# A change to a kernel

A Trainium2 kernel in Tile. Each change is traced through the code before it is run; then its result is given, and at the end why.

## The inputs

From the reference program:

~~~python
D_MODEL = 1024
BATCH = 1
SEQ = 256
DEPTH = 2
SSD_HEADS = 16
SSD_HEAD_DIM = 64
D_SSD = SSD_HEADS * SSD_HEAD_DIM
SSD_GROUPS = 2
SSD_STATE = 128
SSD_CONV = 4
SSD_CHUNK = 256
CONV_DIM = D_SSD + 2 * SSD_GROUPS * SSD_STATE
ATT_HEADS = 8
ATT_HEAD_DIM = 128
D_ATT = ATT_HEADS * ATT_HEAD_DIM
IDX_HEADS = 8
IDX_HEAD_DIM = 64
TOPK_MAX = 256
Q_BLOCK = 128
ROPE_THETA = 500000.0
ATT_ROPE_DIM = ATT_HEAD_DIM // 4
IDX_ROPE_DIM = IDX_HEAD_DIM // 4
D_MIX = D_SSD + D_ATT
D_FF = 2816
EPS = 1e-6
MIX_SPLITS = (D_SSD, CONV_DIM, SSD_HEADS, D_ATT, D_ATT, D_ATT,
              IDX_HEADS * IDX_HEAD_DIM, IDX_HEAD_DIM, IDX_HEADS)
SPLIT_POINTS = tuple(int(p) for p in np.cumsum(MIX_SPLITS)[:-1])
D_IN_PROJ = sum(MIX_SPLITS)
kernel_name = 'hybrid_ssd_dsa_macaron'
_drawn_inputs = setup_inputs
def setup_inputs(seed: int = 0) -> dict:
    key = jax.random.key(seed)
    ks = jax.random.split(key, 20)
    f32 = jnp.float32
    def dense(k, shape, fan_in):
        return jax.random.normal(k, shape, f32) * fan_in ** -0.5
    def gain(k, shape):
        return 1.0 + 0.02 * jax.random.normal(k, shape, f32)
    x = jax.random.normal(ks[0], (BATCH, SEQ, D_MODEL), f32)
    offset = jax.random.randint(ks[1], (BATCH, 1), 0, 1024, dtype=jnp.int32)
    positions = (offset + jnp.arange(SEQ, dtype=jnp.int32)[None, :]).astype(jnp.int32)
    dt0 = jnp.exp(jax.random.uniform(ks[10], (DEPTH, SSD_HEADS), f32,
                                     minval=math.log(1e-3), maxval=math.log(1e-1)))
    dt_bias = dt0 + jnp.log(-jnp.expm1(-dt0))
    a_log = jnp.log(jax.random.uniform(ks[11], (DEPTH, SSD_HEADS), f32, minval=1.0, maxval=16.0))
    return {
        'x': x,
        'positions': positions,
        'norm_ffn1': gain(ks[2], (DEPTH, D_MODEL)),
        'w_ffn1_in': dense(ks[3], (DEPTH, D_MODEL, 2 * D_FF), D_MODEL),
        'w_ffn1_out': dense(ks[4], (DEPTH, D_FF, D_MODEL), D_FF),
        'norm_mix': gain(ks[5], (DEPTH, D_MODEL)),
        'w_mix_in': dense(ks[6], (DEPTH, D_MODEL, D_IN_PROJ), D_MODEL),
        'conv_w': dense(ks[7], (DEPTH, SSD_CONV, CONV_DIM), SSD_CONV),
        'conv_b': 0.02 * jax.random.normal(ks[8], (DEPTH, CONV_DIM), f32),
        'dt_bias': dt_bias,
        'a_log': a_log,
        'd_skip': 1.0 + 0.1 * jax.random.normal(ks[9], (DEPTH, SSD_HEADS), f32),
        'ssd_norm': gain(ks[12], (DEPTH, D_SSD)),
        'w_mix_out': dense(ks[13], (DEPTH, D_MIX, D_MODEL), D_MIX),
        'norm_ffn2': gain(ks[14], (DEPTH, D_MODEL)),
        'w_ffn2_in': dense(ks[15], (DEPTH, D_MODEL, 2 * D_FF), D_MODEL),
        'w_ffn2_out': dense(ks[16], (DEPTH, D_FF, D_MODEL), D_FF),
        'final_norm': gain(ks[17], (D_MODEL,)),
    }
def setup_inputs(seed=0):
    import zlib
    import numpy as np
    out = dict(_drawn_inputs(seed))
    spreads = {}
    factors = {'ssd_norm': 3.013, 'norm_ffn2': 4.445, 'final_norm': 2.87}
    for name, (base, spread) in spreads.items():
        noise = np.random.default_rng([zlib.crc32(name.encode()), seed]).standard_normal(out[name].shape)
        drawn = base * np.exp(spread * noise) if base else spread * noise
        out[name] = jnp.asarray(drawn.astype(out[name].dtype))
    for name, factor in factors.items():
        out[name] = (out[name] * factor).astype(out[name].dtype)
    return out
~~~

## The kernel

This version passes the check below. Parts that the changes do not touch are left out, as marked.

~~~python
from contextlib import ExitStack
import concourse.bass as bass
import concourse.tile as tile
from concourse import mybir
from concourse._compat import with_exitstack
from concourse.masks import make_identity
F32 = mybir.dt.float32
FR = mybir.dt.float32r
I32 = mybir.dt.int32
AF = mybir.ActivationFunctionType
ALU = mybir.AluOpType
AX = mybir.AxisListType
P = 128
D = 1024
L = 256
NT = L // P
DEPTH = 2
DFF = 2816
KD = D // P
H_SSD = 16
HD_SSD = 64
G_SSD = 2
D_SSD = 1024
H_ATT = 8
TOPK = 64
C_Z, C_XBC, C_DT, C_Q, C_K, C_V, C_QI, C_KI, C_WI, C_END = (
    0, 1024, 2560, 2576, 3600, 4624, 5648, 6160, 6224, 6232)
EPS = 1e-6
NEG = -1.0e30
TAKEN = -2.0e30
TWO_PI = 6.283185307179586
def _pieces12(value, n):
    import numpy as np
    parts, rest = [], float(value)
    for i in range(n):
        p = np.float32(rest)
        if i < n - 1:
            p = (p.view(np.uint32) & np.uint32(0xFFFFF000)).view(np.float32)
        parts.append(float(p))
        rest -= float(p)
    return parts
@with_exitstack
def hybrid_kernel(
# ... lines 44 to 48 left out
):
    nc = tc.nc
    PSUM = bass.MemoryType.PSUM
    const = ctx.enter_context(tc.tile_pool(name="const", bufs=1))
    wraw = ctx.enter_context(tc.tile_pool(name="wraw", bufs=3))
    whl = ctx.enter_context(tc.tile_pool(name="whl", bufs=3))
    tT = ctx.enter_context(tc.tile_pool(name="tT", bufs=32))
    small = ctx.enter_context(tc.tile_pool(name="small", bufs=2))
    s1 = ctx.enter_context(tc.tile_pool(name="s1", bufs=5))
    mm = ctx.enter_context(tc.tile_pool(name="mm", bufs=2, space=PSUM))
    ac = ctx.enter_context(tc.tile_pool(name="ac", bufs=2, space=PSUM))
    sd = ctx.enter_context(tc.tile_pool(name="sd", bufs=2, space=PSUM))
    tp = ctx.enter_context(tc.tile_pool(name="tp", bufs=2, space=PSUM))
    def bank(pool):
        return pool.tile([P, 512], F32, name=pool.name, tag=pool.name)
    turns, strict = [0], [False]
    def pin(ins):
        return tc.keep_in_program_order(ins) if strict[0] else ins
    def main_bank(wide):
        turns[0] += 1
        return bank(ac if wide and turns[0] % 4 >= 2 else mm)
    def row1k(dtype=F32):
        return s1.tile([P, 256], dtype, name="s1k", tag="s1k")
    def ttile():
        return tT.tile([P, L], FR, name="tT", tag="tT")
    def bc(ap, shape, axis):
        return ap.unsqueeze(axis).to_broadcast(shape)
    class Stream:
        LOADS, BLOCKS = 3, 3
        def __init__(self):
            self.plan, self.raws, self.ready = [], [], []
            self.loaded = self.split = self.freed = 0
        def load(self):
            while self.loaded < min(self.split + self.LOADS, len(self.plan)):
                n, pieces = self.plan[self.loaded]
                raw = wraw.tile([P, 2048], F32, name="raw", tag="raw")
                for dst, src in pieces(raw):
                    nc.sync.dma_start(dst, src)
                self.raws.append(raw)
                self.loaded += 1
        def ahead(self, most=99):
            while most and self.split < min(self.freed + self.BLOCKS, len(self.plan)):
                self.load()
                n, raw = self.plan[self.split][0], self.raws.pop(0)
                hi = whl.tile([P, 2048], FR, name="whi", tag="whi")
                lo = whl.tile([P, 2048], FR, name="wlo", tag="wlo")
                pin(nc.scalar.copy(hi[:, :n], raw[:, :n]))
                pin(nc.vector.tensor_sub(lo[:, :n], raw[:, :n], hi[:, :n].bitcast(F32)))
                self.ready.append((hi, lo))
                self.split += 1
                most -= 1
        def take(self):
            return self.ready.pop(0)
        def done(self):
            self.freed += 1
            self.ahead()
    class Flow:
        def __init__(self):
            self.put_off, self.side = [], []
        def defer(self, fn, units=1):
            self.put_off.append((units, fn))
        def step(self):
            while self.side:
                gen = self.side.pop(0)
                try:
                    next(gen)
                except StopIteration:
                    continue
                self.side.append(gen)
                return True
            return False
        def unit(self, steps=1):
            put_off, self.put_off = self.put_off, []
            for units, fn in put_off:
                if units > 1:
                    self.put_off.append((units - 1, fn))
                else:
                    fn()
            for _ in range(steps):
                self.step()
        def until(self, ready):
            while not ready():
                if not self.step():
                    self.unit(0)
    stream, flow = Stream(), Flow()
    def three(ps, xhl, t, whi, wlo, first, last):
        xh, xl = (v[:, t * P:(t + 1) * P] for v in xhl)
        nc.tensor.matmul(ps, xh, whi, start=first, stop=False)
        nc.tensor.matmul(ps, xh, wlo, start=False, stop=False)
        nc.tensor.matmul(ps, xl, whi, start=False, stop=last)
    HALVES = ((0, 4), (4, 8))
    FIRST = ((0, 1), (1, 2), (2, 4), (4, 6), (6, 8))
    MIX_COLS = {
        "idx0": [(C_QI, 300)],
        "idx1": [(C_QI + 300, C_END - C_QI - 300), (C_DT, H_SSD)],
    }
    for name, c0 in (("z", C_Z), ("q", C_Q), ("k", C_K), ("v", C_V)):
        for n in range(2):
            MIX_COLS[f"{name}{n}"] = [(c0 + 512 * n, 512)]
    MIX_ORDER = ["idx0", "idx1", 8, "z0", 10, 0, "z1", 2, 4, "q0", 6, "q1", "k0", "k1", "v0", "v1"]
    X_BEFORE = {0: [(0, 0)], 1: [(1, 0)], 2: [], 4: [(0, 1), (1, 1)], 6: []}
    def plan_ffn(w_in, w_out, first):
        wv = w_in.rearrange("(k p) (u n) -> p k u n", p=P, u=2)
        for g in range(DFF // 256):
            for k0, k1 in FIRST if first and g == 0 else HALVES:
                def pieces(raw, g=g, k0=k0, k1=k1):
                    if first and g == 0:
                        for t, c in X_BEFORE[k0]:
                            nc.sync.dma_start(h_res[:, t, c * 512:(c + 1) * 512],
                                              x[0, t * P:(t + 1) * P, c * 512:(c + 1) * 512])
                    v = raw[:, :512 * (k1 - k0)].rearrange("p (k u n) -> p k u n", k=k1 - k0, u=2)
                    if k1 == k0 + 1:
                        return [(v[:, 0], wv[:, k0, :, g * 256:(g + 1) * 256])]
                    return [(v[:, :, u, :], wv[:, k0:k1, u, g * 256:(g + 1) * 256]) for u in range(2)]
                stream.plan.append((512 * (k1 - k0), pieces))
        plan_out(w_out)
    def plan_out(w):
        wv = w.rearrange("(k p) n -> p k n", p=P)
        for j in range(w.shape[0] // 256):
            stream.plan.append((2048, lambda raw, j=j: [(raw.rearrange("p (k n) -> p k n", k=2),
                                                         wv[:, 2 * j:2 * j + 2, :])]))
    def plan_mix(w_in, w_out):
        wm = w_in.rearrange("(k p) n -> p k n", p=P)
        for what in MIX_ORDER:
            if isinstance(what, int):
                c0 = C_XBC + what * P
                stream.plan.append((2048, lambda raw, c0=c0: [(raw.rearrange("p (k n) -> p k n", k=KD),
                                                               wm[:, :, c0:c0 + 256])]))
                continue
            cols = MIX_COLS[what]
            n = sum(c for _, c in cols)
            for k0, k1 in HALVES:
                def pieces(raw, cols=cols, n=n, k0=k0, k1=k1):
                    v = raw[:, :4 * n].rearrange("p (k n) -> p k n", k=4)
                    o, got = 0, []
                    for c0, c in cols:
                        got.append((v[:, :, o:o + c], wm[:, k0:k1, c0:c0 + c]))
                        o += c
                    return got
                stream.plan.append((4 * n, pieces))
        plan_out(w_out)
    for l in range(DEPTH):
        plan_ffn(w_ffn1_in[l], w_ffn1_out[l], l == 0)
        plan_mix(w_mix_in[l], w_mix_out[l])
        plan_ffn(w_ffn2_in[l], w_ffn2_out[l], False)
    def project(norm, n, wide=True):
        hl = []
        for t in range(NT):
            ps = main_bank(wide)[:, :n]
            for i, (k0, k1) in enumerate(HALVES):
                if t == 0:
                    hl.append(stream.take())
                for k in range(k0, k1):
                    hi, lo = (v[:, (k - k0) * n:(k - k0 + 1) * n] for v in hl[i])
                    three(ps, norm.xT[k], t, hi, lo, k == 0, k == KD - 1)
                if t == NT - 1:
                    stream.done()
                if i == 0:
                    flow.step()
            yield t, ps
    def project_first(norm, n):
        pss = [main_bank(True)[:, :n] for _ in range(NT)]
        for k0, k1 in FIRST:
            hl = stream.take()
            for k in range(k0, k1):
                hi, lo = (v[:, (k - k0) * n:(k - k0 + 1) * n] for v in hl)
                for t in range(NT):
                    three(pss[t], norm.xT[k], t, hi, lo, k == 0, k == KD - 1)
            stream.done()
        yield from enumerate(pss)
    h_res = const.tile([P, NT, D], F32, name="h_res")
    ident = const.tile([P, P], F32, name="ident")
    make_identity(nc, ident)
    rows0 = const.tile([8, P], F32, name="rows0")
    nc.sync.dma_start(rows0, norm_ffn1[0].rearrange("(k p) -> k p", p=P))
    gains0 = const.tile([P, 8], F32, name="gains0")
    mhalf = const.tile([P, 1], F32, name="mhalf")
    nc.gpsimd.memset(mhalf, -0.5)
    ones = const.tile([P, P], F32, name="ones")
    nc.gpsimd.memset(ones, 1.0)
    mask01 = const.tile([P, L], F32, name="mask01")
    nc.gpsimd.memset(mask01, 1.0)
    nc.gpsimd.affine_select(out=mask01[:, :P], in_=mask01[:, :P], compare_op=ALU.is_ge, fill=0.0,
                            base=0, pattern=[[1, P]], channel_multiplier=-1)
    triu = mask01[:, :P]
    causneg = const.tile([P, L], F32, name="causneg")
    nc.gpsimd.memset(causneg, 0.0)
    nc.gpsimd.affine_select(out=causneg[:, P:], in_=causneg[:, P:], compare_op=ALU.is_ge, fill=NEG,
                            base=0, pattern=[[-1, P]], channel_multiplier=1)
    pick_f = const.tile([64, H_SSD], F32, name="pick_f")
    nc.gpsimd.memset(pick_f, 0.0)
    for base in (0, 32):
        nc.gpsimd.affine_select(out=pick_f, in_=pick_f, compare_op=ALU.not_equal, fill=1.0,
                                base=-base, pattern=[[-1, H_SSD]], channel_multiplier=1)
    pick = const.tile([64, H_SSD], FR, name="pick")
    c2s = []
    for l in range(DEPTH):
        c2 = const.tile([P, NT, 64], F32, name=f"c2_{l}")
        nc.gpsimd.memset(c2, 0.0)
        c2s.append(c2)
    gains = const.tile([P, 64], F32, name="gains")
    convs = const.tile([P, 120], F32, name="convs")
    heads = const.tile([P, 3, DEPTH, H_SSD], F32, name="heads")
    a_neg = const.tile([P, DEPTH, H_SSD], F32, name="a_neg")
    def gain(i, l, k):
        if (i, l) == (0, 0):
            return gains0[:, k:k + 1]
        c = 16 * i + 8 * l + k
        return gains[:, c:c + 1]
    def first_gains():
        pg = bank(tp)
        nc.tensor.transpose(pg[:, 0:8], rows0, ident[:8, :8])
        pin(nc.vector.tensor_copy(gains0, pg[:, 0:8]))
    NF = 24
    ropes = {}
    for name, n in (("att", 16), ("idx", 8)):
        ropes[name] = (const.tile([P, NT, 2 * n], F32, name=f"cc_{name}"),
                       const.tile([P, NT, 2 * n], F32, name=f"ss_{name}"), n)
    def setup():
        def later(*a, **k):
            tc.keep_in_program_order(nc.sync.dma_start(*a, **k))
        with tc.tile_pool(name="setup", bufs=1, reuse_waits="tile") as tmp:
            rows = tmp.tile([64, P], F32, name="rows")
# ... lines 272 to 274 left out
            crows = tmp.tile([120, P], F32, name="crows")
# ... lines 276 to 278 left out
            pos_i = tmp.tile([P, NT], I32, name="pos_i")
            later(pos_i, positions.rearrange("o (t p) -> p (o t)", p=P), allow_slow_non_contiguous=True)
            frq = tmp.tile([P, NF], F32, name="frq")
            later(frq, inv_freq.partition_broadcast(P))
# ... lines 283 to 293 left out
            pos = tmp.tile([P, NT], F32, name="pos")
            nc.vector.tensor_copy(pos, pos_i)
            ang = tmp.tile([P, NT, NF], F32, name="ang")
            turn = tmp.tile([P, NT, NF], F32, name="turn")
# ... lines 298 to 300 left out
            RND = 12582912.0
# ... lines 302 to 308 left out
            PI_IN = 3.1415925
            nc.vector.tensor_scalar(ang, ang, PI_IN, -PI_IN, op0=ALU.min, op1=ALU.max)
            quarter = tmp.tile([P, NT, NF], F32, name="quarter")
# ... lines 312 to 314 left out
            cos_f = tmp.tile([P, NT, NF], F32, name="cos_f")
            sin_f = tmp.tile([P, NT, NF], F32, name="sin_f")
# ... lines 317 to 327 left out
    def rope(eng, v, t, which, nh):
        cc, ss, n = ropes[which]
        m1 = row1k()
        m2 = row1k()
        m1 = m1[:, :nh * 2 * n].rearrange("p (h c) -> p h c", h=nh)
        m2 = m2[:, :nh * 2 * n].rearrange("p (h c) -> p h c", h=nh)
        eng.tensor_tensor(m1, v[:, :, 0:2 * n], bc(cc[:, t], [P, nh, 2 * n], 1), ALU.mult)
        eng.tensor_tensor(m2[:, :, 0:n], v[:, :, n:2 * n], bc(ss[:, t, 0:n], [P, nh, n], 1), ALU.mult)
        eng.tensor_tensor(m2[:, :, n:2 * n], v[:, :, 0:n], bc(ss[:, t, n:2 * n], [P, nh, n], 1), ALU.mult)
        eng.tensor_tensor(v[:, :, 0:2 * n], m1, m2, ALU.add)
    def split_scaled(ps, parts, t):
        parts = [([v[:, t * P:(t + 1) * P] for v in hl], g, ps[:, i * P:(i + 1) * P])
                 for i, (hl, g) in enumerate(parts)]
        for (hi, _), g, src in parts:
            pin(nc.scalar.activation(hi, src, AF.Copy, scale=g))
        for (hi, lo), g, src in parts:
            pin(nc.vector.scalar_tensor_tensor(lo, src, g, hi.bitcast(F32),
                                               op0=ALU.mult, op1=ALU.subtract))
    def inv_rms(parts, n, name):
        m = small.tile([P, 1], F32, name=f"ms_{name}", bufs=4)
        if len(parts) == 2:
            nc.vector.tensor_add(m, parts[0], parts[1])
            src = m
        else:
            src = parts[0]
        nc.vector.tensor_scalar(m, src, 1.0 / n, EPS, op0=ALU.mult, op1=ALU.add)
        r = small.tile([P, 1], F32, name=f"r_{name}", bufs=4)
        nc.gpsimd.tensor_tensor(r, m, mhalf, ALU.pow)
        return r
    def square_sum(src, name):
        junk = small.tile([P, 512], F32, name="junk", bufs=1)
        s = small.tile([P, 1], F32, name=f"ssq_{name}", bufs=4)
        pin(nc.scalar.activation(junk, src, AF.Square, accum_out=s))
        return s
    class Norm:
        def __init__(self, gi, l):
            self.gi, self.l = gi, l
            self.xT = None
            self.r = [None] * NT
            self.parts = {t: [] for t in range(NT)}
        def square(self, t, c):
            self.parts[t].append(square_sum(h_res[:, t, c * 512:(c + 1) * 512], "x"))
            if len(self.parts[t]) == 2:
                self.r[t] = inv_rms(self.parts[t], D, "x")
        def take(self, t, c, square=True):
            if self.xT is None:
                self.xT = [(ttile(), ttile()) for _ in range(KD)]
            src = h_res[:, t, c * 512:(c + 1) * 512]
            def rest():
                ps = bank(tp)
                for i in range(4):
                    nc.tensor.transpose(ps[:, i * P:(i + 1) * P], src[:, i * P:(i + 1) * P], ident)
                split_scaled(ps, [(self.xT[4 * c + i], gain(self.gi, self.l, 4 * c + i))
                                  for i in range(4)], t)
                if square:
                    self.square(t, c)
            return rest
    def out_product(yT, n, scale, after, need=None):
        acc = {}
        def one(t, c, kt, hl, first, last):
            hi, lo = hl
            o = (kt % 2) * 1024 + c * 512
            three(acc[t, c], yT[kt], t, hi[:, o:o + 512], lo[:, o:o + 512], first, last)
# ... lines 391 to 422 left out
    def ffn(first, norm, after):
        NG = DFF // 256
        with tc.tile_pool(name="ff", bufs=1, reuse_waits="tile") as fp:
            hT = [None] * (2 * NG)
            def turn(g, t, hs, ps):
                for f in range(2):
                    nc.tensor.transpose(ps[:, f * L + t * P:f * L + (t + 1) * P],
                                        hs[:, t, f * P:(f + 1) * P], ident)
                if t == NT - 1:
                    hi = fp.tile([P, 512], FR, name="hT_hi", bufs=NG)
                    lo = fp.tile([P, 512], FR, name="hT_lo", bufs=NG)
                    nc.scalar.copy(hi, ps)
                    nc.vector.tensor_sub(lo, ps, hi.bitcast(F32))
                    for f in range(2):
                        hT[2 * g + f] = (hi[:, f * L:(f + 1) * L], lo[:, f * L:(f + 1) * L])
            for g in range(NG):
                if first and g == 1:
                    flow.side.append(setup())
                hs = fp.tile([P, NT, 256], F32, name="hs", bufs=3)
                ps_t = bank(tp)
                for t, ps in (project_first if first and g == 0 else project)(norm, 512):
                    if norm.r[t] is None:
                        for c in range(2):
                            norm.square(t, c)
                        strict[0] = t == 0
                    flow.unit()
                    sg = row1k()
                    nc.scalar.activation(sg, ps[:, 0:256], AF.Silu, scale=norm.r[t])
                    nc.vector.scalar_tensor_tensor(hs[:, t], ps[:, 256:512], norm.r[t], sg,
                                                   op0=ALU.mult, op1=ALU.mult)
                    flow.defer(lambda g=g, t=t, hs=hs, ps_t=ps_t: turn(g, t, hs, ps_t))
            out_product(hT, 2 * NG, 0.5, after)
    def mixer(l, norm, after):
        with ExitStack() as mctx:
            s8 = mctx.enter_context(tc.tile_pool(name=f"s8_{l}", bufs=5, reuse_waits="tile"))
            s6 = mctx.enter_context(tc.tile_pool(name=f"s6_{l}", bufs=2, reuse_waits="tile"))
            ms = mctx.enter_context(tc.tile_pool(name=f"ms_{l}", bufs=1, reuse_waits="tile"))
            s2 = mctx.enter_context(tc.tile_pool(name=f"s2_{l}", bufs=3, reuse_waits="tile"))
            def big8():
                return s8.tile([P, 2048], F32, name="s8", tag="s8")
            def six():
                return s6.tile([P, 1536], F32, name="s6", tag="s6")
            def two():
                return s2.tile([P, 512], F32, name="s2", tag="s2")
# ... lines 467 to 469 left out
            wi = ms.tile([P, NT, 8], F32, name="wi")
            dtv = ms.tile([P, NT, H_SSD], F32, name="dtv")
            rb = ms.tile([P, L], F32, name="rb")
            dt = ms.tile([P, NT, H_SSD], F32, name="dt")
            cs = ms.tile([P, NT, H_SSD], F32, name="cs")
            csT = ms.tile([64, L], FR, name="csT")
            sz, xs = (big8().rearrange("p (t c) -> p t c", t=NT) for _ in range(2))
            kT, qT = (big8().rearrange("p (h c) -> p h c", h=H_ATT) for _ in range(2))
            vv = big8().rearrange("p (t c) -> p t c", t=NT)
            chan, bias, yT = {}, [None] * NT, [None] * 16
            def steps():
                if l == 0:
                    tc.keep_in_program_order(nc.scalar.activation(a_neg, heads[:, 1], AF.Exp))
                    nc.vector.tensor_scalar(a_neg, a_neg, -1.0, None, op0=ALU.mult)
                def tl(name):
                    return ms.tile([P, NT * H_SSD], F32, name=name)
                v = dtv.rearrange("p t h -> p (t h)")
                e, z, z2, p = tl("sp_e"), tl("sp_z"), tl("sp_z2"), tl("sp_p")
                nc.vector.scalar_tensor_tensor(e, v, -1.0, v, op0=ALU.mult, op1=ALU.min)
                tc.keep_in_program_order(nc.scalar.activation(e, e, AF.Exp))
                yield
                nc.vector.tensor_scalar(z, e, 2.0, None, op0=ALU.add)
                nc.vector.reciprocal(z, z)
                nc.vector.tensor_mul(z, z, e)
                nc.vector.tensor_mul(z2, z, z)
                nc.vector.tensor_scalar(p, z2, 1.0 / 15, None, op0=ALU.mult)
                for c in (13, 11, 9, 7, 5, 3):
                    nc.vector.scalar_tensor_tensor(p, p, 1.0 / c, z2, op0=ALU.add, op1=ALU.mult)
                nc.vector.scalar_tensor_tensor(p, p, 1.0, z, op0=ALU.add, op1=ALU.mult)
                nc.vector.tensor_scalar(z, v, 0.0, None, op0=ALU.max)
                nc.vector.scalar_tensor_tensor(dt.rearrange("p t h -> p (t h)"), p, 2.0, z,
                                               op0=ALU.mult, op1=ALU.add)
                adt = ms.tile([P, NT, H_SSD], F32, name="adt")
                nc.vector.tensor_mul(adt, dt, bc(a_neg[:, l], [P, NT, H_SSD], 1))
                yield
                ps = bank(sd)
                nc.tensor.matmul(ps[:, 0:16], triu, adt[:, 0], start=True, stop=True)
                nc.tensor.matmul(ps[:, 16:32], ones, adt[:, 0], start=True, stop=False)
                nc.tensor.matmul(ps[:, 16:32], triu, adt[:, 1], start=False, stop=True)
                nc.vector.tensor_copy(cs.rearrange("p t h -> p (t h)"), ps[:, 0:32])
                chi = ms.tile([P, NT, H_SSD], FR, name="chi")
                nc.vector.tensor_copy(chi, cs)
                c2 = c2s[l]
                nc.vector.tensor_copy(c2[:, :, 0:16], chi.bitcast(F32))
                nc.vector.tensor_sub(c2[:, :, 32:48], cs, chi.bitcast(F32))
                yield
                ps = bank(tp)
                for t in range(NT):
                    nc.tensor.transpose(ps[0:64, t * P:(t + 1) * P], c2[:, t], ident)
                nc.scalar.copy(csT, ps[0:64, :L])
                yield
            def index():
                for t in range(NT):
                    rope(nc.gpsimd, idx_tm[:, t, 0:576].rearrange("p (h c) -> p h c", h=9), t, "idx", 9)
                    nc.gpsimd.tensor_copy(idx_tm[:, t, 576:640], idx_tm[:, t, 512:576])
                yield
                for t in range(NT):
                    ps = bank(tp)
                    for f in range(4):
                        nc.tensor.transpose(ps[:, f * P:(f + 1) * P], idx_tm[:, t, f * P:(f + 1) * P], ident)
                    nc.scalar.copy(idxT[:, 0:4, t * P:(t + 1) * P], ps.rearrange("p (f c) -> p f c", f=4))
                    ps = bank(tp)
                    nc.tensor.transpose(ps[:, 0:P], idx_tm[:, t, 512:640], ident)
                    nc.scalar.copy(idxT[:, 4, t * P:(t + 1) * P], ps[:, 0:P])
                    yield
                for t in range(NT):
# ... lines 536 to 538 left out
                    score = ms.tile([P, L], F32, name="score")[:, :nk]
                    for h0 in range(0, 8, 2 * per):
                        pse = [bank(sd) for _ in range(2)]
                        for j in range(2 * per):
                            h = h0 + j
                            b0 = 64 * (j % 2)
                            nc.tensor.matmul(pse[j % 2][:, j // 2 * nk:(j // 2 + 1) * nk],
                                             idxT[b0:b0 + 64, h // 2, t * P:(t + 1) * P],
                                             idxT[b0:b0 + 64, 4, 0:nk], start=True, stop=True)
                        for odd in range(2):
                            rl = two()
                            nc.scalar.activation(rl, pse[odd], AF.Relu, scale=0.125)
                            for j in range(per):
                                h = h0 + 2 * j + odd
                                nc.vector.scalar_tensor_tensor(score, rl[:, j * nk:(j + 1) * nk],
                                                               wi[:, t, h:h + 1],
                                                               neg if h == 0 else score,
                                                               op0=ALU.mult, op1=ALU.add)
                        yield
                    cur = score
                    work = [ms.tile([P, L], F32, name="work", bufs=2)[:, :nk] for _ in range(2)]
                    for i in range(TOPK // 8):
                        m8 = ms.tile([P, 8], F32, name="m8", bufs=2)
                        nc.vector.max(m8, cur)
                        nxt = work[i % 2]
                        nc.vector.match_replace(nxt, m8, cur, TAKEN)
# ... lines 565 to 567 left out
                    b = ms.tile([P, nk], F32, name=f"bias{t}")
                    nc.vector.tensor_scalar(b, cur, TAKEN, -1.0, op0=ALU.is_equal, op1=ALU.add)
                    nc.vector.scalar_tensor_tensor(b, b, -NEG, neg, op0=ALU.mult, op1=ALU.add)
                    bias[t] = b
                    yield
            def conv(c, ps):
                xr = ms.tile([P, L + 3], F32, name="xr", bufs=2)
                nc.gpsimd.memset(xr[:, 0:3], 0.0)
                nc.vector.tensor_mul(xr[:, 3:], ps, rb)
                def w(j):
                    o = (l * 4 + j) * 12 + c
                    return convs[:, o:o + 1]
                o = 96 + l * 12 + c
                acc = row1k()
                nc.scalar.activation(acc, xr[:, 0:L], AF.Identity, scale=w(0), bias=convs[:, o:o + 1])
                for j in range(1, 4):
                    nc.vector.scalar_tensor_tensor(acc, xr[:, j:j + L], w(j), acc, op0=ALU.mult, op1=ALU.add)
                dst = ms.tile([P, L], F32, name="chan" if c < 8 else "bcs", bufs=4)
                nc.scalar.activation(dst, acc, AF.Silu)
# ... lines 587 to 589 left out
            def by_token(q):
                for t in range(NT):
                    ps = bank(tp)
                    for i in range(4):
                        nc.tensor.transpose(ps[:, i * P:(i + 1) * P],
                                            chan[4 * q + i][:, t * P:(t + 1) * P], ident)
                    nc.scalar.copy(xs[:, t, 512 * q:512 * q + 512], ps)
            def ssd():
                yield from steps()
                cb = ms.tile([P, G_SSD, 384], F32, name="cb")
                for g in range(G_SSD):
                    ps = bank(sd)
                    bm, cm = chan[8 + g], chan[10 + g]
                    nc.tensor.matmul(ps[:, 0:L], bm[:, 0:P], cm, start=True, stop=True)
                    nc.tensor.matmul(ps[:, L:L + P], bm[:, P:L], cm[:, P:L], start=True, stop=True)
                    nc.vector.tensor_mul(cb[:, g, 0:L], ps[:, 0:L], mask01)
                    nc.vector.tensor_mul(cb[:, g, L:384], ps[:, L:384], triu)
                yield
                for g in range(G_SSD):
                    ms4 = []
                    for h0 in (0, 4):
                        m = six()
                        m0 = m[:, 0:1024].rearrange("p (h c) -> p h c", h=4)
                        m1 = m[:, 1024:1536].rearrange("p (h c) -> p h c", h=4)
                        ms4.append((m0, m1))
                        for h in (0, 2):
                            ps = bank(sd)
                            for j in range(2):
                                hh = 8 * g + h0 + h + j
                                nc.tensor.matmul(ps[:, j * L:(j + 1) * L],
                                                 pick[:, hh:hh + 1].to_broadcast([64, P]), csT,
                                                 start=True, stop=True)
                            for j in range(2):
                                hh = 8 * g + h0 + h + j
                                row = ps[:, j * L:(j + 1) * L]
                                nc.vector.tensor_scalar(m0[:, h + j], row, cs[:, 0, hh:hh + 1], 0.0,
                                                        op0=ALU.subtract, op1=ALU.min)
                                nc.scalar.activation(m1[:, h + j], row[:, P:], AF.Relu, scale=-1.0,
                                                     bias=cs[:, 1, hh:hh + 1])
                        nc.scalar.activation(m0, m0, AF.Exp)
                        nc.scalar.activation(m1, m1, AF.Exp, scale=-1.0)
                        for h in range(4):
                            hh = 8 * g + h0 + h
                            nc.vector.scalar_tensor_tensor(m0[:, h], m0[:, h], dt[:, 0, hh:hh + 1],
                                                           cb[:, g, 0:L], op0=ALU.mult, op1=ALU.mult)
                            nc.vector.scalar_tensor_tensor(m1[:, h], m1[:, h], dt[:, 1, hh:hh + 1],
                                                           cb[:, g, L:384], op0=ALU.mult, op1=ALU.mult)
                        yield
                    half = xs[:, :, 512 * g:512 * g + 512]
                    pss = [bank(ac) for _ in range(NT)]
                    for t in range(NT):
                        ps = pss[t]
                        for h in range(8):
                            o = ps[:, h * 64:(h + 1) * 64]
                            m0, m1 = ms4[h // 4]
                            nc.tensor.matmul(o, m0[:, h % 4, t * P:(t + 1) * P],
                                             half[:, 0, h * 64:(h + 1) * 64],
                                             start=True, stop=(t == 0))
                            if t:
                                nc.tensor.matmul(o, m1[:, h % 4], half[:, 1, h * 64:(h + 1) * 64],
                                                 start=False, stop=True)
                    finish_y(g, half, pss)
                    yield
            def finish_y(g, half, pss):
                sq = [None] * NT
                for t in range(NT):
                    y = half[:, t].rearrange("p (h c) -> p h c", c=HD_SSD)
                    nc.gpsimd.tensor_tensor(y, y, bc(heads[:, 2, l, 8 * g:8 * g + 8], [P, 8, HD_SSD], 2),
                                            ALU.mult)
                def gate():
                    for t in range(NT):
                        y = half[:, t]
                        nc.vector.tensor_add(y, pss[t], y)
                        nc.vector.tensor_mul(y, y, sz[:, t, 512 * g:512 * g + 512])
                        sq[t] = square_sum(y, "y")
                    flow.defer(scale)
                def scale():
                    for t in range(NT):
                        rg = inv_rms([sq[t]], D_SSD // G_SSD, "y")
                        nc.vector.tensor_scalar(half[:, t], half[:, t], rg, None, op0=ALU.mult)
                    flow.defer(turn_y)
                def turn_y():
                    for t in range(NT):
                        ps = bank(tp)
                        for i in range(4):
                            nc.tensor.transpose(ps[:, i * P:(i + 1) * P], half[:, t, i * P:(i + 1) * P], ident)
                        ks = range(4 * g, 4 * g + 4)
                        for k in ks:
                            if yT[k] is None:
                                yT[k] = (ttile(), ttile())
                        split_scaled(ps, [(yT[k], gain(3, l, k)) for k in ks], t)
                flow.defer(gate)
            def attention():
                while bias[1] is None:
                    yield
                for hg in range(0, H_ATT, 4):
# ... lines 686 to 688 left out
                    for t in range(NT):
# ... lines 690 to 692 left out
                        nmax, ssum, rinv = (ms.tile([P, 4], F32, name=n, bufs=2)
# ... lines 694 to 738 left out
            def turn(v, dst, n, t):
                pt = bank(tp)
                for i in range(4):
                    nc.tensor.transpose(pt[:, i * P:(i + 1) * P], v[:, i * P:(i + 1) * P], ident)
                nc.scalar.copy(dst[:, 4 * n:4 * n + 4, t * P:(t + 1) * P],
                               pt.rearrange("p (h c) -> p h c", h=4))
            def rms_row():
                ps = bank(sd)
                for t in range(NT):
                    nc.tensor.matmul(ps[:, t * P:(t + 1) * P], r[t].to_broadcast([P, P]), ident,
                                     start=True, stop=True)
                nc.scalar.copy(rb, ps[:, :L])
            flow.until(lambda: not flow.side)
            for what in MIX_ORDER:
# ... lines 753 to 771 left out
                for t, ps in project(norm, n, kind not in "qkv"):
                    flow.unit()
                    if what == "idx0":
                        nc.scalar.activation(idx_tm[:, t, 0:300], ps, AF.Copy, scale=r[t])
                    elif what == "idx1":
                        nc.scalar.activation(idx_tm[:, t, 300:576], ps[:, 0:276], AF.Copy, scale=r[t])
                        nc.vector.tensor_scalar(wi[:, t], ps[:, 276:284], r[t], float(8 ** -0.5),
                                                op0=ALU.mult, op1=ALU.mult)
                        nc.vector.scalar_tensor_tensor(dtv[:, t], ps[:, 284:300], r[t], heads[:, 0, l],
                                                       op0=ALU.mult, op1=ALU.add)
                    elif kind == "z":
                        nc.scalar.activation(sz[:, t, 512 * half:512 * half + 512], ps, AF.Silu, scale=r[t])
                    elif kind == "v":
                        nc.scalar.activation(vv[:, t, 512 * half:512 * half + 512], ps, AF.Copy, scale=r[t])
                    else:
                        v = two()
                        nc.scalar.activation(v, ps, AF.Copy, scale=r[t])
                        rope(nc.gpsimd, v.rearrange("p (h c) -> p h c", h=4), t, "att", 4)
                        flow.defer(lambda v=v, dst=qT if kind == "q" else kT, half=half, t=t:
                                   turn(v, dst, half, t), 2)
                if what == "idx1":
# ... lines 793 to 796 left out
            def need(kt):
                flow.until(lambda: yT[kt] is not None)
            out_product(yT, 16, 1.0, after, need)
    norm = Norm(0, 0)
    strict[0] = True
    stream.load()
    first_gains()
# ... lines 804 to 806 left out
            norm.take(t, c, False)()
    for l in range(DEPTH):
        nxt = Norm(1, l)
        ffn(l == 0, norm, nxt.take)
        norm, nxt = nxt, Norm(2, l)
        mixer(l, norm, nxt.take)
        norm = nxt
        if l + 1 < DEPTH:
            nxt = Norm(0, l + 1)
            ffn(False, norm, nxt.take)
            norm = nxt
        else:
            tail = ctx.enter_context(tc.tile_pool(name="tail", bufs=1))
            fin = tail.tile([P, D], F32, name="fin")
            nc.scalar.dma_start(fin, final_norm.partition_broadcast(P))
            parts = {t: [] for t in range(NT)}
            def finish(t, c):
                parts[t].append(square_sum(h_res[:, t, c * 512:(c + 1) * 512], "x"))
                if c:
                    rr = inv_rms(parts[t], D, "x")
                    for cc in range(2):
                        v = h_res[:, t, cc * 512:(cc + 1) * 512]
                        nc.vector.scalar_tensor_tensor(v, v, rr, fin[:, cc * 512:(cc + 1) * 512],
                                                       op0=ALU.mult, op1=ALU.mult)
                        nc.sync.dma_start(out[0, t * P:(t + 1) * P, cc * 512:(cc + 1) * 512], v)
            ffn(False, norm, finish)
_INS = ["x", "positions", "norm_ffn1", "w_ffn1_in", "w_ffn1_out", "norm_mix", "w_mix_in", "conv_w",
        "conv_b", "dt_bias", "a_log", "d_skip", "ssd_norm", "w_mix_out", "norm_ffn2", "w_ffn2_in",
        "w_ffn2_out", "final_norm"]
def kernel(**inputs):
    import numpy as _np
    import concourse.bacc as _bacc
    import concourse.tile as _tile
    from concourse import mybir as _mybir
    from concourse.bass_utils import run_bass_kernel_spmd as _run
    nc = _bacc.Bacc("TRN2", target_bir_lowering=False, num_devices=1)
    arrays, args = {}, []
    def give(name, a):
        arrays[f"in_{name}_dram"] = a
        args.append(nc.dram_tensor(f"in_{name}_dram", a.shape, _mybir.dt.from_np(a.dtype),
                                   kind="ExternalInput").ap())
    for name in _INS:
        give(name, _np.ascontiguousarray(inputs[name]))
    freq = _np.concatenate([500000.0 ** -(_np.arange(0, d, 2, dtype=_np.float64) / d) for d in (32, 16)])
    give("inv_freq", freq.astype(_np.float32))
    args.append(nc.dram_tensor("out_0_dram", (1, L, D), F32, kind="ExternalOutput").ap())
    with _tile.TileContext(nc) as tc:
        hybrid_kernel(tc, *args)
    r = _run(nc, [arrays], core_ids=[0])
    return r.results[0]["out_0_dram"]
~~~

## The check

Each version is built for the chip and then run in the instruction-level simulator with its race detector on. The run must end, and the outputs must be finite and agree with the reference within bounds. A version can fail by a data race, a semaphore race, a deadlock, NaN or inf, wrong values, a read of memory that it has not written, or a refusal by the build. The simulator fills memory that was never written with NaN and refuses most reads of bytes that still belong to an earlier tile. Tile gives a tile its slot at its first write; tiles of one tag take their slots in the order in which the code first writes them, while other ready work may be reordered; a deadlock over slots is found when the kernel is built.

## Change 1, to the kernel above

~~~diff
--- before.py
+++ after.py
@@ -16,6 +16,7 @@
 NT = L // P
 DEPTH = 2
 DFF = 2816
+WARM = 8
 KD = D // P
 H_SSD = 16
 HD_SSD = 64
@@ -92,8 +93,11 @@
                 n, raw = self.plan[self.split][0], self.raws.pop(0)
                 hi = whl.tile([P, 2048], FR, name="whi", tag="whi")
                 lo = whl.tile([P, 2048], FR, name="wlo", tag="wlo")
-                pin(nc.scalar.copy(hi[:, :n], raw[:, :n]))
-                pin(nc.vector.tensor_sub(lo[:, :n], raw[:, :n], hi[:, :n].bitcast(F32)))
+                parts = 2 if 3 <= self.split < 6 else 1
+                for i in range(parts):
+                    o = slice(i * n // parts, (i + 1) * n // parts)
+                    pin(nc.scalar.copy(hi[:, o], raw[:, o]))
+                    pin(nc.vector.tensor_sub(lo[:, o], raw[:, o], hi[:, o].bitcast(F32)))
                 self.ready.append((hi, lo))
                 self.split += 1
                 most -= 1
@@ -216,6 +220,11 @@
                     three(pss[t], norm.xT[k], t, hi, lo, k == 0, k == KD - 1)
             stream.done()
         yield from enumerate(pss)
+    ones = const.tile([P, P], F32, name="ones")
+    nc.gpsimd.memset(ones, 1.0)
+    idle = bank(sd)
+    for _ in range(WARM):
+        nc.tensor.matmul(idle[:, 0:P], ones, ones, start=True, stop=True)
     h_res = const.tile([P, NT, D], F32, name="h_res")
     ident = const.tile([P, P], F32, name="ident")
     make_identity(nc, ident)
@@ -224,8 +233,6 @@
     gains0 = const.tile([P, 8], F32, name="gains0")
     mhalf = const.tile([P, 1], F32, name="mhalf")
     nc.gpsimd.memset(mhalf, -0.5)
-    ones = const.tile([P, P], F32, name="ones")
-    nc.gpsimd.memset(ones, 1.0)
     mask01 = const.tile([P, L], F32, name="mask01")
     nc.gpsimd.memset(mask01, 1.0)
     nc.gpsimd.affine_select(out=mask01[:, :P], in_=mask01[:, :P], compare_op=ALU.is_ge, fill=0.0,
@@ -488,19 +495,19 @@
                 nc.vector.scalar_tensor_tensor(e, v, -1.0, v, op0=ALU.mult, op1=ALU.min)
                 tc.keep_in_program_order(nc.scalar.activation(e, e, AF.Exp))
                 yield
-                nc.vector.tensor_scalar(z, e, 2.0, None, op0=ALU.add)
+                nc.gpsimd.tensor_scalar(z, e, 2.0, None, op0=ALU.add)
                 nc.vector.reciprocal(z, z)
-                nc.vector.tensor_mul(z, z, e)
-                nc.vector.tensor_mul(z2, z, z)
-                nc.vector.tensor_scalar(p, z2, 1.0 / 15, None, op0=ALU.mult)
+                nc.gpsimd.tensor_mul(z, z, e)
+                nc.gpsimd.tensor_mul(z2, z, z)
+                nc.gpsimd.tensor_scalar(p, z2, 1.0 / 15, None, op0=ALU.mult)
                 for c in (13, 11, 9, 7, 5, 3):
-                    nc.vector.scalar_tensor_tensor(p, p, 1.0 / c, z2, op0=ALU.add, op1=ALU.mult)
-                nc.vector.scalar_tensor_tensor(p, p, 1.0, z, op0=ALU.add, op1=ALU.mult)
-                nc.vector.tensor_scalar(z, v, 0.0, None, op0=ALU.max)
-                nc.vector.scalar_tensor_tensor(dt.rearrange("p t h -> p (t h)"), p, 2.0, z,
+                    nc.gpsimd.scalar_tensor_tensor(p, p, 1.0 / c, z2, op0=ALU.add, op1=ALU.mult)
+                nc.gpsimd.scalar_tensor_tensor(p, p, 1.0, z, op0=ALU.add, op1=ALU.mult)
+                nc.gpsimd.tensor_scalar(z, v, 0.0, None, op0=ALU.max)
+                nc.gpsimd.scalar_tensor_tensor(dt.rearrange("p t h -> p (t h)"), p, 2.0, z,
                                                op0=ALU.mult, op1=ALU.add)
                 adt = ms.tile([P, NT, H_SSD], F32, name="adt")
-                nc.vector.tensor_mul(adt, dt, bc(a_neg[:, l], [P, NT, H_SSD], 1))
+                nc.gpsimd.tensor_mul(adt, dt, bc(a_neg[:, l], [P, NT, H_SSD], 1))
                 yield
                 ps = bank(sd)
                 nc.tensor.matmul(ps[:, 0:16], triu, adt[:, 0], start=True, stop=True)
@@ -622,11 +629,11 @@
                             for j in range(2):
                                 hh = 8 * g + h0 + h + j
                                 row = ps[:, j * L:(j + 1) * L]
-                                nc.vector.tensor_scalar(m0[:, h + j], row, cs[:, 0, hh:hh + 1], 0.0,
-                                                        op0=ALU.subtract, op1=ALU.min)
+                                nc.scalar.activation(m0[:, h + j], row, AF.Relu, scale=-1.0,
+                                                     bias=cs[:, 0, hh:hh + 1])
                                 nc.scalar.activation(m1[:, h + j], row[:, P:], AF.Relu, scale=-1.0,
                                                      bias=cs[:, 1, hh:hh + 1])
-                        nc.scalar.activation(m0, m0, AF.Exp)
+                        nc.scalar.activation(m0, m0, AF.Exp, scale=-1.0)
                         nc.scalar.activation(m1, m1, AF.Exp, scale=-1.0)
                         for h in range(4):
                             hh = 8 * g + h0 + h
@@ -822,13 +829,20 @@
             parts = {t: [] for t in range(NT)}
             def finish(t, c):
                 parts[t].append(square_sum(h_res[:, t, c * 512:(c + 1) * 512], "x"))
-                if c:
-                    rr = inv_rms(parts[t], D, "x")
-                    for cc in range(2):
-                        v = h_res[:, t, cc * 512:(cc + 1) * 512]
-                        nc.vector.scalar_tensor_tensor(v, v, rr, fin[:, cc * 512:(cc + 1) * 512],
-                                                       op0=ALU.mult, op1=ALU.mult)
-                        nc.sync.dma_start(out[0, t * P:(t + 1) * P, cc * 512:(cc + 1) * 512], v)
+                v, f = h_res[:, t, c * 512:(c + 1) * 512], fin[:, c * 512:(c + 1) * 512]
+                if c == 0:
+                    nc.vector.tensor_mul(v, v, f)
+                    return
+                rr = inv_rms(parts[t], D, "x")
+                step = 512 // (t + 1)
+                for o in range(0, 512, step):
+                    a = slice(o, o + step)
+                    nc.scalar.activation(h_res[:, t, a], h_res[:, t, a], AF.Copy, scale=rr)
+                    nc.sync.dma_start(out[0, t * P:(t + 1) * P, a], h_res[:, t, a])
+                    b = slice(512 + o, 512 + o + step)
+                    nc.vector.scalar_tensor_tensor(h_res[:, t, b], h_res[:, t, b], rr, fin[:, b],
+                                                   op0=ALU.mult, op1=ALU.mult)
+                    nc.sync.dma_start(out[0, t * P:(t + 1) * P, b], h_res[:, t, b])
             ffn(False, norm, finish)
 _INS = ["x", "positions", "norm_ffn1", "w_ffn1_in", "w_ffn1_out", "norm_mix", "w_mix_in", "conv_w",
         "conv_b", "dt_bias", "a_log", "d_skip", "ssd_norm", "w_mix_out", "norm_ffn2", "w_ffn2_in",
~~~

### Trace

1. The hunks, in order.
 - `WARM = 8`: a module constant.
 - `Stream.ahead`: the copy and subtract for plan entries 3, 4, 5 become two column pieces each (tags raw, whi, wlo).
 - Before `h_res`: `ones` moves up, and eight matmuls go into `idle = bank(sd)`.
 - The old `ones` lines go.
 - `steps`: elementwise ops on z, z2, p, dt, adt move from VectorE to GpSimd, with `reciprocal` left on VectorE.
 - `ssd`: the m0 argument is made by a ScalarE Relu, and the Exp gains `scale=-1.0`.
 - `finish`: column half 0 is multiplied by `fin` early; half 1 still gets both factors; out-DMAs are cut finer for t = 1.

2. Do the split pieces cover the whole block? `FIRST` gives entries 0 to 4 the widths 512, 512, 1024, 1024, 1024; entry 5 is g = 1, half 0, with 2048. For entry 3, `slice(i * n // parts, (i + 1) * n // parts)` gives 0:512 and 512:1024. Entry 5 gives 0:1024 and 1024:2048. Entry 2 and entry 6 have parts = 1 and the slice 0:n. So every byte `three` reads is written. `self.split` is constant inside the inner loop, since `self.split += 1` stands after it.

3. Can the split deadlock over slots or under `pin`? The first writes are still hi, then lo, one pair per block. Pinned order on ScalarE is copy 0, copy 1, and on VectorE sub 0, sub 1; sub i needs only copy i, and copy 1 needs only raw. No copy waits on a subtract of its own block. The raw slot is freed after the last subtract, as an accessor. Nothing circular arises.

4. Are the warm matmuls legal and ordered? Both operands are `ones`, [128,128] fp32 in SBUF, written by `nc.gpsimd.memset(ones, 1.0)` before them in program order; the output is `idle[:, 0:P]`, 512 bytes in one bank. Each has start=True, stop=True, so nothing is carried. All eight are TensorE writes to one bank in a full-height tile; the Trainium skill's page on PSUM says matmul writes land in issue order, and the collision it describes between TensorE writes is for different row tiles.

5. What does the never-read bank do to tag sd? It takes one of two slots at its first write. The release hangs on its accessors, the eight matmuls, which wait only for a memset. The next sd users, such as `rms_row`, write their columns with start=True before reading `ps[:, :L]`, so no ones leak into a sum. The bank's `has_written` bits are cleared by that start flag. `ones` is still one tile in `const`, so no space is added, and its later reader in `steps` sees the same name.

6. Does the move to GpSimd touch PSUM? The changed operands are z, e, z2, p, v, dt, adt, a_neg: `tl` and `dtv` come from `ms`, a_neg from `const`; all SBUF. The PSUM copy `nc.vector.tensor_copy(cs..., ps[:, 0:32])` stays on VectorE. No PSUM operand crosses over.

7. Is the data flow across engines intact? e is written by VectorE, then by ScalarE Exp; GpSimd writes z = e + 2; VectorE takes the reciprocal in place; GpSimd computes z*e, z*z, p. Each is a tracked tile access, so Tile places the waits. The Pool-after-Pool hazard the skill describes needs another core's partitions; every op here is elementwise on the same partitions, so each core reads its own. For c = 13 the step is p = (p + 1/13)*z2, on to c = 3, then (p + 1)*z: same expressions, same order. z is then overwritten by max(v,0) after p's last read of it, in order on one engine.

8. Are these forms legal there? `tensor_scalar` and `scalar_tensor_tensor` with immediates and fp32 tensors on GpSimd: the skill does not list the latter by engine. The printed kernel shows GpSimd `tensor_tensor` with broadcasts in `rope`, which covers the shape of `bc(a_neg[:, l], ...)`: [P,2,16] with a zero step. The form of `scalar_tensor_tensor` remains the one open risk; nothing printed forbids it.

9. Could GpSimd queue order make a cycle? Its neighbours include `rope` (needs s1k slots and idx, q or k data), conv's memset, and `finish_y`. The new ops wait for dtv, Exp and the reciprocal, none of which depends on a later GpSimd op. The `tl` tiles have one use each per layer, with bufs=1 and distinct names, so no slot is awaited within the layer. No cycle is visible.

10. Does the decay keep its sign? Old: m0 = min(row − cs, 0), then exp(m0). New: Relu(−row + cs) = max(cs − row, 0) = −min(row − cs, 0), then Exp with scale −1. Equal. First trip g = 0, h0 = 0, h = 0, j = 0: hh = 0, m0[:,0] takes row 0:256, bias `cs[:, 0, 0:1]`. Last trip g = 1, h0 = 4, h = 2, j = 1: hh = 15, m0[:,3]. All four heads are written before the Exp over m0, whose single scale now fits all of them. One engine instead of two reads the sd bank, which leaves less to order. The bias is a [128,1] fp32 operand, the form m1 already takes.

11. `finish` for t = 0: c = 0 takes the square sum of v, then `nc.vector.tensor_mul(v, v, f)`. Does the sum see the scaled value? The Square is traced earlier, and its read is ordered before the write as WAR. c = 1: the sum of the raw half 1, which no multiply has touched; `inv_rms` adds two parts. step = 512: a = 0:512 gets Copy with scale rr on h*fin; b = 512:1024 gets h*rr*fin. Both halves carry both factors exactly once.

12. For t = 1: step = 256, o = 0, 256; a = 0:256, 256:512; b = 512:768, 768:1024. The out columns are disjoint and complete, each DMA following the write of its own slice. The scale AP `rr` is [P,1] fp32, the same use as `scale=r[t]`.

13. Does the order c = 0 before c = 1 hold? `out_product` is partly left out. The old `if c:` branch already needed both parts and both finished column halves when c = 1 came, so a reverse order would have failed there. Both paths return None, as before. `fin` is loaded by DMA before either read in program order, and the earlier read of half 0 is tracked.

14. Lines of attention, conv, index, setup and out_product are left out; nothing in the diff renames what they could use.

15. Weighing: no wrong value, race or cycle was found. The riskiest new access is GpSimd's in-place chain on z and p between VectorE's reciprocal and the adt matmul, closed by Tile's tracking, both at `nc.vector.reciprocal(z, z)` and between the Pool ops themselves. The residual doubt is a build refusal of a GpSimd form. The forecast is a pass.

Verdict before the run: it passes the check (chance of passing: 84 in 100).

### Result

The version was refused by the build.

~~~text
ValueError: I-2724: Engine Pool is invalid for TensorScalarPtr instruction. Must be DVE. A scalar_tensor_tensor runs only on the Vector engine (DVE), and the compiler refuses the program. Use nc.vector.scalar_tensor_tensor
  line 132, in unit: self.step()
  line 118, in step: next(gen)
  line 605, in ssd: yield from steps()
  line 504, in steps: nc.gpsimd.scalar_tensor_tensor(p, p, 1.0 / c, z2, op0=ALU.add, op1=ALU.mult)
~~~

## Trying a fix

The build refuses a `TensorScalarPtr` instruction on engine Pool: `scalar_tensor_tensor` runs only on the Vector engine. The traceback ends at line 504, the Horner loop in `steps`, at its first turn, c = 13. The change moved eight such calls per layer to `nc.gpsimd`: six in that loop, the one with 1.0, and the one that writes `dt`. Step 8 left this form as an open risk but judged nothing against it. The Pool `tensor_scalar` and `tensor_mul` calls before line 504 were accepted. A repair has to remove all eight refused instructions. Returning them to `nc.vector` would do, but would undo most of the move. Each instead becomes a Pool `tensor_scalar` followed by a Pool two-tensor op, in place on `p`, so the chain stays on GpSimd.

~~~diff
--- before.py
+++ after.py
@@ -502,9 +502,11 @@
                 nc.gpsimd.tensor_scalar(p, z2, 1.0 / 15, None, op0=ALU.mult)
                 for c in (13, 11, 9, 7, 5, 3):
-                    nc.gpsimd.scalar_tensor_tensor(p, p, 1.0 / c, z2, op0=ALU.add, op1=ALU.mult)
-                nc.gpsimd.scalar_tensor_tensor(p, p, 1.0, z, op0=ALU.add, op1=ALU.mult)
+                    nc.gpsimd.tensor_scalar(p, p, 1.0 / c, None, op0=ALU.add)
+                    nc.gpsimd.tensor_mul(p, p, z2)
+                nc.gpsimd.tensor_scalar(p, p, 1.0, None, op0=ALU.add)
+                nc.gpsimd.tensor_mul(p, p, z)
                 nc.gpsimd.tensor_scalar(z, v, 0.0, None, op0=ALU.max)
-                nc.gpsimd.scalar_tensor_tensor(dt.rearrange("p t h -> p (t h)"), p, 2.0, z,
-                                               op0=ALU.mult, op1=ALU.add)
+                nc.gpsimd.tensor_scalar(p, p, 2.0, None, op0=ALU.mult)
+                nc.gpsimd.tensor_tensor(dt.rearrange("p t h -> p (t h)"), p, z, ALU.add)
                 adt = ms.tile([P, NT, H_SSD], F32, name="adt")
                 nc.gpsimd.tensor_mul(adt, dt, bc(a_neg[:, l], [P, NT, H_SSD], 1))
~~~

No `scalar_tensor_tensor` is left on Pool, and the forms used instead were accepted at earlier lines or stand in `rope`. The arithmetic keeps its order; an intermediate stored as fp32 changes at most a rounding. No tile or space is added, and every op stays on its own partitions. What remains is a second fault that the refusal hid, in the later Relu, the warm matmuls or `finish`; the trace found none, so a pass is likely. Chance of passing: 85 in 100.

The patched version passed the check.

The run confirms that `steps` builds on GpSimd with two-op forms and that the outputs stay within bounds; it was not run on a chip, and no hunk was tested alone. The patch cures the fault for the check, since the refused instruction is gone. It keeps the whole move to GpSimd, giving up only the fused form: sixteen Pool instructions per layer stand where eight stood. No other printed Pool call has that form. One detail of the description before the run is corrected here: the last of the eight replacements is not wholly in place on `p`, since its `tensor_tensor` writes `dt`.

## Why change 1 failed

The deciding rule is the build's own: an instruction kind may be bound to one engine, whatever its operands, dtype or memory. Here it comes from the message. Before the change these lines were protected because each printed `scalar_tensor_tensor` stood on `nc.vector`; operands that all lie in SBUF satisfy the PSUM rule but not this one.

On a chip. The build refuses this version, so no program exists and nothing reaches a chip.

The trace in hindsight. Step 8 failed. It asked the right question of `nc.gpsimd.scalar_tensor_tensor(p, p, 1.0 / c, z2, ...)` and called it an open risk, but answered it only with "nothing printed forbids it", which treats the absence of a rule as permission. The GpSimd `tensor_tensor` in `rope` that it names bears on the shape of the `adt` multiply, and says nothing for `scalar_tensor_tensor`, a different instruction. The printed passing code had a hint, though no proof: every printed `scalar_tensor_tensor` stands on `nc.vector`, while GpSimd is given `tensor_tensor`, `tensor_copy`, `memset` and `affine_select`. The Trainium skill's page "VectorE: DVE Perf Modes" names `scalar_tensor_tensor` among the Vector instructions whose start partitions the compiler back end compares. That is a weaker hint, since `tensor_tensor`, which GpSimd also runs, stands in the same list.

Step 15 then ranked the chain on z and p as the riskiest access and left the refusal as residual doubt, though it would be met before any run.

Steps 2 and 6 hold: the split pieces cover each block, and the moved operands all lie in SBUF.

To carry over. When a change moves vector instructions to GpSimd, check each instruction kind, not only its operands and memory: `scalar_tensor_tensor` is refused there, while the `tensor_scalar`, `tensor_mul` and `tensor_tensor` forms of the patched version are accepted.
